# A change to a kernel

A Trainium2 kernel in raw Bass for eight cores. Each change is traced through the code before it is run; then its result is given, and at the end why.

## The inputs

From the reference program:

~~~python
D_MODEL = 1024
BATCH = 8
SEQ = 4096
DEPTH = 2
SSD_EXPAND = 2
SSD_D_INNER = SSD_EXPAND * D_MODEL
SSD_HEAD_DIM = 64
SSD_N_HEADS = SSD_D_INNER // SSD_HEAD_DIM
SSD_N_GROUPS = 8
SSD_HEADS_PER_GROUP = SSD_N_HEADS // SSD_N_GROUPS
SSD_D_STATE = 128
SSD_CONV_WIDTH = 4
SSD_CHUNK = 128
SSD_CONV_DIM = SSD_D_INNER + 2 * SSD_N_GROUPS * SSD_D_STATE
SSD_IN_DIM = SSD_D_INNER + SSD_CONV_DIM + SSD_N_HEADS
ATTN_HEAD_DIM = 64
ATTN_N_Q_HEADS = D_MODEL // ATTN_HEAD_DIM
ATTN_N_KV_HEADS = 4
ATTN_REP = ATTN_N_Q_HEADS // ATTN_N_KV_HEADS
ATTN_WINDOW = 128
ATTN_QKV_DIM = (ATTN_N_Q_HEADS + 2 * ATTN_N_KV_HEADS) * ATTN_HEAD_DIM
D_FF = 4 * D_MODEL
N_MIXERS = 2
N_SSD_LAYERS = (DEPTH + 1) // 2
N_ATTN_LAYERS = DEPTH // 2
NORM_EPS = 1e-6
def setup_inputs(seed: int = 0) -> dict:
    key = jax.random.key(seed)
    ks = jax.random.split(key, 24)
    f32 = jnp.float32
    def normal(k, shape, scale):
        return jax.random.normal(k, shape, f32) * scale
    def gain(k, shape):
        return 1.0 + 0.05 * jax.random.normal(k, shape, f32)
    x = jax.random.normal(ks[0], (BATCH, SEQ, D_MODEL), f32)
    ssd_w_in = normal(ks[1], (N_SSD_LAYERS, D_MODEL, SSD_IN_DIM), D_MODEL ** -0.5)
    ssd_conv_w = normal(ks[2], (N_SSD_LAYERS, SSD_CONV_WIDTH, SSD_CONV_DIM), SSD_CONV_WIDTH ** -0.5)
    ssd_conv_b = normal(ks[3], (N_SSD_LAYERS, SSD_CONV_DIM), 0.02)
    dt0 = jnp.exp(jax.random.uniform(ks[4], (N_SSD_LAYERS, SSD_N_HEADS), f32,
                                     math.log(1e-3), math.log(1e-1)))
    ssd_dt_bias = dt0 + jnp.log(-jnp.expm1(-dt0))
    ssd_a_log = jnp.log(jax.random.uniform(ks[5], (N_SSD_LAYERS, SSD_N_HEADS), f32, 1.0, 16.0))
    ssd_d = gain(ks[6], (N_SSD_LAYERS, SSD_N_HEADS))
    ssd_norm_w = gain(ks[7], (N_SSD_LAYERS, SSD_D_INNER))
    ssd_w_out = normal(ks[8], (N_SSD_LAYERS, SSD_D_INNER, D_MODEL), SSD_D_INNER ** -0.5)
    attn_w_qkv = normal(ks[9], (N_ATTN_LAYERS, D_MODEL, ATTN_QKV_DIM), D_MODEL ** -0.5)
    attn_b_qkv = normal(ks[10], (N_ATTN_LAYERS, ATTN_QKV_DIM), 0.02)
    attn_sinks = normal(ks[11], (N_ATTN_LAYERS, ATTN_N_Q_HEADS), 1.0)
    attn_w_o = normal(ks[12], (N_ATTN_LAYERS, ATTN_N_Q_HEADS * ATTN_HEAD_DIM, D_MODEL),
                      (ATTN_N_Q_HEADS * ATTN_HEAD_DIM) ** -0.5)
    attn_b_o = normal(ks[13], (N_ATTN_LAYERS, D_MODEL), 0.02)
    mlp_w_up = normal(ks[14], (DEPTH, D_MODEL, D_FF), D_MODEL ** -0.5)
    mlp_w_down = normal(ks[15], (DEPTH, D_FF, D_MODEL), D_FF ** -0.5)
    mix_pre_norm = gain(ks[16], (DEPTH, D_MODEL))
    mix_post_norm = gain(ks[17], (DEPTH, D_MODEL))
    ffn_pre_norm = gain(ks[18], (DEPTH, D_MODEL))
    ffn_post_norm = gain(ks[19], (DEPTH, D_MODEL))
    return {
        "x": x,
        "ssd_w_in": ssd_w_in, "ssd_conv_w": ssd_conv_w, "ssd_conv_b": ssd_conv_b,
        "ssd_dt_bias": ssd_dt_bias, "ssd_a_log": ssd_a_log, "ssd_d": ssd_d,
        "ssd_norm_w": ssd_norm_w, "ssd_w_out": ssd_w_out,
        "attn_w_qkv": attn_w_qkv, "attn_b_qkv": attn_b_qkv, "attn_sinks": attn_sinks,
        "attn_w_o": attn_w_o, "attn_b_o": attn_b_o,
        "mlp_w_up": mlp_w_up, "mlp_w_down": mlp_w_down,
        "mix_pre_norm": mix_pre_norm, "mix_post_norm": mix_post_norm,
        "ffn_pre_norm": ffn_pre_norm, "ffn_post_norm": ffn_post_norm,
    }
~~~

## The kernel

This version passes the check below. Parts that the changes do not touch are left out, as marked.

~~~python
import numpy as np
from contextlib import ExitStack
import concourse.bass as bass
import concourse.mybir as mybir
from concourse.bass_utils import run_bass_kernel_spmd
F32, BF16 = mybir.dt.float32, mybir.dt.bfloat16
AF = mybir.ActivationFunctionType
ALU = mybir.AluOpType
AX = mybir.AxisListType
T = 512
NCH = 4
L = 4096
NT = L // T
# ... lines 14 to 16 left out
NITEM = 2 * NT
# ... lines 18 to 44 left out
    def inc(self, ins, key, by=1):
        self.n += by
        self.at[key] = self.n
        ins.then_inc(self.sem, by)
# ... lines 49 to 51 left out
    def wait_ge(self, sem, value):
        pass
# ... lines 54 to 69 left out
    def wait_ge(self, count, key):
        value = 0 if isinstance(self.e, Dry) else count.at[key]
        if value > self.seen.get(count, 0):
            self.seen[count] = value
            self.e.wait_ge(count.sem, value)
# ... lines 75 to 93 left out
def turns(*gens):
    gens = list(gens)
    while gens:
        for g in list(gens):
            try:
                step = next(g)
# ... lines 100 to 103 left out
def build():
# ... lines 105 to 120 left out
    cl_d = nc.dram_tensor("cum_l", [2, 3, 4, 32, 128], BF16, kind="Internal").ap()
    cr_d = nc.dram_tensor("cum_r", [2, 3, 32, T], BF16, kind="Internal").ap()
    with ExitStack() as es:
# ... lines 124 to 173 left out
        ynT = carve([16, T], BF16)
        zs = carve([NCH, 256], BF16)
        xraw = carve([4, T + 8], BF16)
        xcB = carve([3, T], BF16)
        xcC = [carve([T], BF16) for _ in range(2)]
        xbt = carve([NCH, 384], BF16)
        xdt, xw = carve([NCH, 256], BF16), carve([NCH, 256], BF16)
        DI = carve([4, 128], BF16)
        Eb = [carve([T], F32) for _ in range(2)]
        Gm = carve([T], F32)
        MT = carve([4, T], BF16)
        yi = [carve([512], F32) for _ in range(2)]
        yg = carve([NCH, 256], BF16)
        rhsG, lhsG = carve([4 * T], BF16), carve([4 * 128], BF16)
        dc = carve([T], F32)
        csp = carve([3, T], BF16)
        dt_t, cum_t, ecum, dte, ecl, clS = [carve([NCH, 32], F32) for _ in range(6)]
        diagc = carve([NCH, 32], F32)
# ... lines 192 to 196 left out
        Vt = carve([NCH + 1, 256], BF16)
        P4 = [carve([4, 256], BF16) for _ in range(2)]
        PT4 = [carve([1024], BF16) for _ in range(2)]
        ao = [carve([1024], BF16) for _ in range(2)]
# ... lines 201 to 209 left out
        wdt_in, matt_in, ind_in, bo_in = count("wdt_in"), count("matt_in"), count("ind_in"), count("bo_in")
# ... lines 211 to 217 left out
        cs_out = count("cs_out")
        cs_in = [count("cs_in%d" % i) for i in range(2)]
# ... lines 220 to 224 left out
        u_set, ut_set = count("u_set"), count("ut_set")
# ... lines 226 to 229 left out
        xdt_set, xw_set = count("xdt_set"), count("xw_set")
# ... lines 231 to 233 left out
        dt_act, dt_dve, tk_act, tk_dve = count("dt_act"), count("dt_dve"), count("tk_act"), count("tk_dve")
# ... lines 235 to 242 left out
        def units(lane):
            for k in range(NITEM):
                if lane == "A" and k < NT:
                    yield from range(U_SSD, U_SSD + 32)
                    for _ in range(2):
                        yield from range(U_OUT, U_OUT + 8)
                elif lane == "A":
                    yield from range(U_Q, U_Q + 6)
                    for _ in range(2):
                        yield from range(U_O, U_O + 4)
                else:
                    yield from range(U_UP[k // NT], U_UP[k // NT] + 16)
                    for _ in range(2):
                        yield from range(U_DN[k // NT], U_DN[k // NT] + 16)
# ... lines 257 to 265 left out
        def tensor_lanes(e, E):
# ... lines 267 to 276 left out
            def pre_chunk(key, c):
                bk = ps.take(E, "A", ("ut", key, c), (ut_set, (key, c))).bitcast(BF16)
# ... lines 279 to 287 left out
                    yield 3000
            def gemm(lane, job, freed_by, uT, w3, j):
                bk = ps.take(E, lane, job, freed_by)
# ... lines 291 to 297 stand in the diff
                        w3 = weights(lane, 2)
                        for kk in range(2):
                            for c in (2 * pr, 2 * pr + 1):
                                for half in range(2):
                                    if i == 0 and kk == 0:
                                        bk[c, half] = ps.take(E, lane, ("o", lane, item, c, half),
                                                              (post_set, (lane, item, c, half)))
                                        if extra:
# ... lines 306 to 309 left out
                                    m = e.matmul(bk[c, half], src[:, f, c * 128:(c + 1) * 128],
                                                 w3[:, kk, half * 512:(half + 1) * 512],
                                                 start=(f == 0 and not extra), stop=(f == 2 * nu - 1))
                        if i == nu - 1:
# ... lines 314 to 318 left out
                def src_ready(lane, item, f):
                    if lane == "B":
                        E.wait_ge(a_set, (item, f))
                    elif item < NT:
                        E.wait_ge(yt_set, (item, f // 2, f % 2))
                    else:
                        E.wait_ge(at_set, (item, NCH - 1))
# ... lines 326 to 330 left out
                        yield 3000
                for pr in range(2):
                    if pr == 0:
# ... lines 334 to 339 stand in the diff
                yield from post_tail(1)
            def ssd_a(t, g):
                w3 = weights("A", 8)
# ... lines 343 to 387 left out
                for c in range(NCH):
# ... lines 389 to 392 left out
                E.wait_ge(cs_in[g % 2], (t, g))
# ... lines 394 to 400 left out
            def ssd_b(t, g):
# ... lines 402 to 409 left out
                def intra(p):
                    bk = ps.take(E, "A", ("ya", t, g, p), (yi_set, (t, g, p, "sum")))
                    E.wait_ge(xdt_set, (t, g, p))
# ... lines 413 to 442 left out
                for _ in range(3):
                    yield 300
                bk = ps.take(E, "A", ("yt", t, g), (yt_set, (t, g, 1))).bitcast(BF16)
                for jj in range(2):
                    for c in range(NCH):
                        E.wait_ge(yn_set, (t, g, c))
                        m = e.transpose(bk[:, jj * 512 + c * 128:jj * 512 + (c + 1) * 128],
# ... lines 450 to 456 stand in the diff
                for f in range(8):
# ... lines 458 to 466 stand in the diff
                             start=True, stop=True)
                pe.inc(m, ("cl", t))
                bk = ps.take(E, "A", ("tk", t), (tk_dve, (t, "cum")))
                for c in range(NCH):
# ... lines 471 to 481 stand in the diff
                bk = [ps.take(E, "A", ("s", k, gi, i), (p_set, (k, gi, 2 * i + 1))) for i in range(2)]
                E.wait_ge(q_set, (k, 7))
                E.wait_ge(k_set, (k, 1))
# ... lines 485 to 534 left out
            def attention(k):
                E.wait_ge(ut_set, (("a", k), 3))
# ... lines 537 to 563 left out
                yield from project("A", k, aoT, 4, True)
            def lane_a():
                slot_of["A"] = 0
                E.wait_ge(cst_in, 0)
# ... lines 568 to 573 stand in the diff
            def lane_b():
                for m in range(NITEM):
                    slot_of["B"] = m + 1
                    E.wait_ge(ut_set, (("b", m), 3))
# ... lines 578 to 584 left out
                    yield from project("B", m, aT, 16, False)
            return lane_a(), lane_b()
        def scalar_lanes(e, E):
            njunk = [0]
            def square_sum(src, n, scale, accum, key):
# ... lines 590 to 593 left out
                sq_sum.inc(e.activation(junk[i % 2][:, 0:n], src, AF.Square, scale=scale, accum_out=accum), key)
# ... lines 595 to 602 left out
            def pre(k):
                key = ("a", k)
                for s in range(7):
                    if 1 <= s < 5:
# ... lines 607 to 613 stand in the diff
                        yield
                def pair(pr):
                    for _ in range(nu):
                        yield
                def post(pr):
                    E.wait_ge(pe, ("o", lane, item, pr))
                    for cc in range(2):
                        for half in range(2):
                            square_sum(ps.ap(("o", lane, item, 2 * pr + cc, half)), 512, 1.0 / 32.0,
                                       ssp[ln][:, cc, half:half + 1], (lane, item, 2 * pr + cc, half))
                    yield
                    for c in (2 * pr, 2 * pr + 1):
                        if lane == "A":
                            pre_chunk(("b", item), c, hbuf[c % 2], (post_set, (lane, item, c, 1)))
                        yield
                for pr in range(2):
                    if pr == 0:
# ... lines 631 to 636 stand in the diff
            def ssd_a(t, g):
                for j in range(4):
                    if j % 2 == 0:
                        E.wait_ge(pe, ("x", t, g, j))
                        xr_act.inc(e.activation(xraw[:, j, 3:3 + T], ps.ap(("x", t, g, j)), AF.Copy), (t, g, j))
                    yield
                for j in range(4):
                    E.wait_ge(pe, ("cv", t, g, j))
                    col = PC_CONVB + 4 * g + j
                    dst = xcB[:, j, :] if j < 3 else xcC[g % 2]
                    xc_set.inc(e.activation(dst, ps.ap(("cv", t, g, j)), AF.Silu, bias=pcols[:, col:col + 1]), (t, g, j))
                    yield
                for p in range(2):
                    E.wait_ge(pe, ("z", t, g, p))
                    if g or t:
                        E.wait_ge(yg_set, (t, g - 1, p) if g else (t - 1, 7, p))
                    z_set.inc(e.activation(zs[:, 2 * p:2 * p + 2, :], ps.ap(("z", t, g, p)).rearrange("p (c f) -> p c f", c=2),
                                           AF.Silu), (t, g, p))
                    yield
                for p in range(2):
                    if p == 0:
                        E.wait_ge(pe, ("tr", t, g, p))
                        if g or t:
                            E.wait_ge(xdt_set, (t, g - 1, 1) if g else (t - 1, 7, 1))
                        tb = ps.ap(("tr", t, g, p)).bitcast(BF16)
                        xb_act.inc(e.activation(xbt[:, 0:2, :], tb[:, 0:768].rearrange("p (c f) -> p c f", c=2), AF.Copy),
                                   (t, g, p))
                    yield
                yield
                for j in range(4):
                    E.wait_ge(pe, ("R", t, g, j))
                    if j >= 2:
                        E.wait_ge(mt_set, (t, g, j - 2))
                    elif g or t:
                        E.wait_ge(mt_set, (t, g - 1, j + 2) if g else (t - 1, 7, j + 2))
                    e_set.inc(e.activation(Eb[j % 2], ps.ap(("R", t, g, j)), AF.Exp), (t, g, j))
                    yield
# ... lines 674 to 680 left out
            def ssd_b(t, g):
# ... lines 682 to 704 left out
                tb = ps.ap(("yt", t, g)).bitcast(BF16)
                for jj in range(2):
                    col = PC_SNW + 2 * g + jj
# ... lines 708 to 714 stand in the diff
                dt_act.inc(e.activation(dc[0:64, :], ps.ap(("dt", t))[0:64, :], AF.Exp, bias=pcols[0:64, PC_DTB:PC_DTB + 1]),
                           (t, "exp"))
# ... lines 717 to 735 stand in the diff
                if gi >= 2 or k > NT:
                    E.wait_ge(pe, ("pt", k, gi - 2) if gi >= 2 else ("pt", k - 1, gi + 14))
                    E.wait_ge(rden_set, (k, gi - 2, "sum") if gi >= 2 else (k - 1, gi + 14, "sum"))
                for i in range(4):
                    p_set.inc(e.activation(P4[par][:, i, :], ps.ap(("s", k, gi, i // 2))[:, (i % 2) * 256:(i % 2) * 256 + 256],
                                           AF.Exp, bias=negm[par][:, i:i + 1], scale=0.125, accum_out=rsum[par][:, i:i + 1]),
                              (k, gi, i))
                esk_act.inc(e.activation(esk[par], esk[par], AF.Exp), (k, gi))
# ... lines 744 to 762 left out
            def attention(k):
# ... lines 764 to 778 left out
                yield from turns(groups(k), pre(k + 1) if k + 1 < NITEM else iter(()))
                yield from project("A", k, 4)
            def lane_a():
# ... lines 782 to 787 stand in the diff
                for m in range(NITEM):
                    for fc in range(32):
                        E.wait_ge(pe, ("up", m, fc))
# ... lines 791 to 794 left out
                    yield from project("B", m, 16)
# ... lines 796 to 801 left out
        def vector_lanes(e, E):
# ... lines 803 to 805 left out
            def ut_chunk(key, c, uT, norm):
                E.wait_ge(pe, ("ut", key, c))
                w = pcols[:, PC_NW + 8 * norm:PC_NW + 8 * norm + 8].unsqueeze(2).broadcast_to([128, 8, 128])
                ut_set.inc(e.tensor_tensor(uT[:, :, c * 128:(c + 1) * 128],
                                           ps.ap(("ut", key, c)).bitcast(BF16).rearrange("p (f t) -> p f t", f=8), w, ALU.mult),
                           (key, c))
            def pre(k):
                for s in range(7):
                    if 1 <= s < 5:
                        c = s - 1
                        E.wait_ge(h_in[c % 2], ("pre", k, c))
                        u_chunk(("a", k), c, hbuf[c % 2])
# ... lines 818 to 824 stand in the diff
                        yield
                def post_tail(pr):
                    for c in (2 * pr, 2 * pr + 1):
                        if lane == "A":
                            ut_chunk(("b", item), c, uTB, 1 if item < NT else 3)
                        yield
                def residual(pr, cc):
                    c = 2 * pr + cc
                    E.wait_ge(rsp_set, (lane, item, pr))
                    E.wait_ge(wp_in[ln], item // NT)
                    hb = hbuf[2 * ln + cc]
                    for half in range(2):
                        bk = ps.ap(("o", lane, item, c, half))
                        pn_mul.inc(e.scalar_tensor_tensor(bk, bk, rsp[ln][:, cc:cc + 1], wpost[ln][:, half * 512:(half + 1) * 512],
                                                          ALU.mult, ALU.mult), (lane, item, c, half))
                    E.wait_ge(h_in[2 * ln + cc], ("post", lane, item, c))
                    for half in range(2):
                        bk = ps.ap(("o", lane, item, c, half))
                        hs = hb[:, half * 512:(half + 1) * 512]
                        E.wait_ge(pn_mul, (lane, item, c, half))
                        post_set.inc(e.tensor_tensor(hs, bk, hs, ALU.add), (lane, item, c, half))
                for pr in range(2):
                    if pr == 0:
# ... lines 848 to 853 stand in the diff
                    yield
                    residual(pr, 1)
                    if lane == "A":
                        for c in (2 * pr, 2 * pr + 1):
                            u_chunk(("b", item), c, hbuf[c % 2])
                    yield
                yield from post_tail(1)
            def ssd_a(t, g):
# ... lines 862 to 881 left out
                for p in range(2):
                    if p == 1:
                        E.wait_ge(pe, ("tr", t, g, p))
                        if g or t:
                            E.wait_ge(xdt_set, prev + (1,))
# ... lines 887 to 892 left out
                g_set.inc(e.tensor_tensor(Gm.rearrange("p (c t) -> p c t", c=NCH),
                                          ps.ap(("G", t, g)).rearrange("p (c t) -> p c t", c=NCH),
                                          cst[:, C_MASK:C_MASK + 128].unsqueeze(1).broadcast_to([128, NCH, 128]), ALU.mult), (t, g))
# ... lines 896 to 917 left out
            def ssd_b(t, g):
# ... lines 919 to 952 left out
                yield
                E.wait_ge(rsg_set, (t, g))
                for c in range(NCH):
# ... lines 956 to 962 stand in the diff
                    E.wait_ge(yg_set, (t - 1, 7, 0))
                dt_dve.inc(e.tensor_scalar(atmp[32:64, :], dc[32:64, :], nA[32:64, 0:1], None, ALU.mult), (t, "a"))
                E.wait_ge(dt_dve, (t, "a"))
                for c in range(NCH):
                    cs = slice(c * 128, (c + 1) * 128)
                    m = e.tensor_tensor_scan(dc[32:64, cs], ones_f[32:64, :], atmp[32:64, cs], 0.0, ALU.mult, ALU.add)
                dt_dve.inc(m, (t, "cum"))
                E.wait_ge(dt_dve, (t, "cum"))
                dt_dve.inc(e.tensor_copy(csp[32:64, 0, :], dc[32:64, :]), (t, "hi"))
                E.wait_ge(dt_dve, (t, "hi"))
                dt_dve.inc(e.tensor_tensor(atmp[32:64, :], dc[32:64, :], csp[32:64, 0, :], ALU.subtract), (t, "r1"))
                E.wait_ge(dt_dve, (t, "r1"))
                dt_dve.inc(e.tensor_copy(csp[32:64, 1, :], atmp[32:64, :]), (t, "mid"))
                E.wait_ge(dt_dve, (t, "mid"))
                dt_dve.inc(e.tensor_tensor(atmp[32:64, :], atmp[32:64, :], csp[32:64, 1, :], ALU.subtract), (t, "r2"))
                E.wait_ge(dt_dve, (t, "r2"))
                dt_dve.inc(e.tensor_copy(csp[32:64, 2, :], atmp[32:64, :]), (t, "lo"))
                for c in range(NCH):
                    last = c * 128 + 127
                    m = e.tensor_scalar(diagc[32:64, c, :], cst[32:64, C_ID + 32:C_ID + 64], dc[32:64, last:last + 1], None,
# ... lines 983 to 992 stand in the diff
                tk_dve.inc(e.tensor_copy(dt_t, tb[:, :, 0:32]), (t, "dt"))
                tk_dve.inc(e.tensor_copy(cum_t, tb[:, :, 32:64]), (t, "cum"))
                E.wait_ge(tk_dve, (t, "cum"))
                tk_dve.inc(e.tensor_tensor(dte, clS, cum_t, ALU.subtract), (t, "dte"))
# ... lines 997 to 1007 stand in the diff
                if gi >= 2 or k > NT:
                    E.wait_ge(p_set, (k, gi - 2, 3) if gi >= 2 else (k - 1, gi + 14, 3))
                for i in range(2):
                    E.wait_ge(pe, ("s", k, gi, i))
                    mr_set.inc(e.reduce_max(mr[par][:, 2 * i:2 * i + 2],
                                            ps.ap(("s", k, gi, i)).rearrange("p (a b) -> p a b", a=2), AX.X), (k, gi, i))
                E.wait_ge(mr_set, (k, gi, 1))
                nm_set.inc(e.scalar_tensor_tensor(negm[par], mr[par], -0.125, nsink[:, gs], ALU.mult, ALU.min), (k, gi, "m"))
                E.wait_ge(nm_set, (k, gi, "m"))
                nm_set.inc(e.tensor_tensor(esk[par], negm[par], nsink[:, gs], ALU.subtract), (k, gi))
            def groups(k):
                row_max(k, 0)
                yield
                for gi in range(16):
                    par = gi % 2
# ... lines 1023 to 1026 left out
                    pt_set.inc(e.tensor_copy(PT4[par], ps.ap(("pt", k, gi)).bitcast(BF16)), (k, gi))
                    E.wait_ge(esk_act, (k, gi))
                    rden_set.inc(e.tensor_tensor(rden[par], esk[par], rsum[par], ALU.add), (k, gi, "sum"))
                    E.wait_ge(rden_set, (k, gi, "sum"))
                    rden_set.inc(e.reciprocal(rden[par], rden[par]), (k, gi))
# ... lines 1032 to 1037 left out
                    ao_set.inc(e.tensor_tensor(o, ps.ap(("pv", k, gi))[:, 0:256].rearrange("p (h d) -> p h d", h=4),
                                               rden[par].unsqueeze(2).broadcast_to([128, 4, 64]), ALU.mult), (k, gi))
# ... lines 1040 to 1042 left out
            def attention(k):
                if k == NT:
# ... lines 1045 to 1060 left out
                else:
# ... lines 1062 to 1066 left out
                    kv_dve.inc(e.tensor_copy(Vt[:, 0, :], Vt[:, NCH, :]), (k, "V0"))
                for _ in range(10):
# ... lines 1069 to 1077 left out
                yield from project("A", k, 4)
            def lane_a():
# ... lines 1080 to 1084 left out
                E.wait_ge(prep_in, 0)
                E.wait_ge(init_a, "nA")
                init_v.inc(e.tensor_scalar(nsink, prep[:, PR_SINK:PR_SINK + 16], -1.0, None, ALU.mult), "nsink")
                init_v.inc(e.tensor_scalar(nA[0:64, :], nA[0:64, :], -1.0, None, ALU.mult), "nA")
# ... lines 1089 to 1094 stand in the diff
                for m in range(NITEM):
                    for fc in range(32):
                        E.wait_ge(relu_set, (m, fc))
                        a_set.inc(e.tensor_tensor(aT[:, fc, :], rl[fc % 2], ps.ap(("up", m, fc)), ALU.mult), (m, fc))
                        yield
                    yield from project("B", m, 16)
            return lane_a(), lane_b()
        def gpsimd_lanes(e, E):
# ... lines 1103 to 1105 left out
                E.wait_ge(rsa_set, (key, c, "eps"))
                rsa_set.inc(e.tensor_tensor(rsa[:, c:c + 1], ssa[:, c:c + 1], mhalf[:, 0:1], ALU.pow), (key, c))
            def pre(k):
                for s in range(7):
# ... lines 1110 to 1116 stand in the diff
                        yield
                def post_tail(pr):
                    for c in range(2):
                        yield
                for pr in range(2):
                    if pr == 0:
# ... lines 1123 to 1128 stand in the diff
                    rsp_set.inc(e.tensor_tensor(rsp[ln], ssp[ln][:, :, 0], ssp[ln][:, :, 1], ALU.add), key + ("sum",))
                    E.wait_ge(rsp_set, key + ("sum",))
                    rsp_set.inc(e.tensor_scalar(rsp[ln], rsp[ln], EPS, None, ALU.add), key + ("eps",))
                    E.wait_ge(rsp_set, key + ("eps",))
                    rsp_set.inc(e.tensor_tensor(rsp[ln], rsp[ln], mhalf[:, 0:2], ALU.pow), key)
                    yield
                    for c in (2 * pr, 2 * pr + 1):
                        if lane == "A":
                            pre_chunk(("b", item), c)
                        yield
                yield from post_tail(1)
            def ssd_a(t, g):
                for _ in range(10):
                    yield
                cs = slice(4 * g, 4 * g + 4)
                prev = (t, g - 1) if g else (t - 1, 7)
                for p in range(2):
                    E.wait_ge(xb_dve if p else xb_act, (t, g, p))
                    E.wait_ge(tk_dve, (t, "w"))
                    pc = slice(2 * p, 2 * p + 2)
                    src = xbt[:, pc, 0:256].rearrange("p c (h d) -> p c h d", h=4)
                    if g or t:
                        E.wait_ge(pe, ("sn",) + prev + (p,))
                    xw_set.inc(e.tensor_tensor(xw[:, pc, :].rearrange("p c (h d) -> p c h d", h=4), src,
                                               per_head(dte[:, pc, cs], 2), ALU.mult), (t, g, p))
                    if g or t:
                        E.wait_ge(pe, ("ya",) + prev + (p,))
                    xdt_set.inc(e.tensor_tensor(xdt[:, pc, :].rearrange("p c (h d) -> p c h d", h=4), src,
                                                per_head(dt_t[:, pc, cs], 2), ALU.mult), (t, g, p))
                    yield
                for _ in range(5):
                    yield
            def ssd_b(t, g):
                for _ in range(8):
# ... lines 1163 to 1165 left out
                E.wait_ge(rsg_set, (t, g, "eps"))
                if g or t:
                    E.wait_ge(yn_set, (t, g - 1, 3) if g else (t - 1, 7, 3))
# ... lines 1169 to 1185 stand in the diff
                    yield
                    yield
                    if gi % 4 == 1 and gi > 4:
# ... lines 1189 to 1192 left out
            def attention(k):
                for _ in range(12):
                    yield
                yield from turns(groups(k), pre(k + 1) if k + 1 < NITEM else iter(()))
                yield from project("A", k, 4)
            def lane_a():
                wdt_in.inc(e.dma_start(out=wdt.rearrange("p a b -> p (a b)"), in_=wdt_d[:, :]), 0, 16)
                ind_in.inc(e.dma_start(out=rhsG, in_=ind_d[:, 0:2048]), "rhs", 16)
                ind_in.inc(e.dma_start(out=lhsG, in_=ind_d[:, 2048:2560]), 0, 16)
                di_cast.inc(e.dma_start(out=db_d.rearrange("g p f -> (g p) f"), in_=di_d.rearrange("g p f -> (g p) f")), 0, 16)
                matt_in.inc(e.dma_start(out=matt_b, in_=msk_d[:, :]), 0, 16)
# ... lines 1204 to 1209 stand in the diff
                for m in range(NITEM):
                    for fc in range(32):
                        yield
                    yield from project("B", m, 16)
            return lane_a(), lane_b()
        def sync_lanes(e, E):
# ... lines 1216 to 1218 left out
            def stage_rows(lane, item):
                if lane == "A":
                    return (x_d, h_d[0]) if item < NT else (h_d[1], h_d[2])
                return (h_d[0], h_d[1]) if item < NT else (h_d[2], o_d)
            def written(lane, item, c):
                if lane == "A" and item >= NT:
                    E.wait_ge(h_out[2 + c % 2], ("B", item - NT, c))
                elif lane == "B":
                    E.wait_ge(h_out[c % 2], ("A", item, c))
            def pre(k):
                for s in range(7):
                    if s < 4:
# ... lines 1231 to 1235 left out
                        elif k == 1:
                            E.wait_ge(u_set, (("a", 0), s + 2))
                        written("A", k, s)
# ... lines 1239 to 1245 stand in the diff
                    if c >= 2:
                        E.wait_ge(h_out[b], (lane, item, c - 2))
                        if lane == "A":
                            E.wait_ge(u_set, (("b", item), c - 2))
                    elif lane == "A" and item + 1 < NITEM:
                        E.wait_ge(u_set, (("a", item + 1), c + 2))
                    elif item:
                        E.wait_ge(h_out[b], (lane, item - 1, c + 2))
                        if lane == "A":
                            E.wait_ge(u_set, (("b", item - 1), c + 2))
                    written(lane, item, c)
                    h_in[b].inc(e.dma_start(out=hbuf[b], in_=rows(stage_rows(lane, item)[0], item % NT, c)),
                                ("post", lane, item, c), 16)
                def pair(pr):
                    for i in range(nu):
                        if i == nu - 2:
                            fetch(2 * pr)
                            fetch(2 * pr + 1)
                        yield
                def post_tail(pr):
                    for c in range(2):
                        yield
                for pr in range(2):
                    if pr == 0:
# ... lines 1270 to 1275 stand in the diff
                    for c in (2 * pr, 2 * pr + 1):
                        b = 2 * ln + c % 2
                        E.wait_ge(post_set, (lane, item, c, 1))
                        h_out[b].inc(e.dma_start(out=rows(stage_rows(lane, item)[1], item % NT, c), in_=hbuf[b]),
                                     (lane, item, c), 16)
                    yield
                yield from post_tail(1)
# ... lines 1283 to 1289 stand in the diff
                    E.wait_ge(cs_out, t)
                if g >= 2 or t:
                    E.wait_ge(pe, ("R", t, g - 2, 3) if g >= 2 else ("R", t - 1, g + 6, 3))
                cs_in[g % 2].inc(e.dma_start(out=lhsG[p0:p0 + 12, :],
                                             in_=cl_d[par].rearrange("i c h s -> (i c) (h s)")[:, 512 * g:512 * g + 512]),
                                 (t, g, "l"), 16)
# ... lines 1296 to 1301 stand in the diff
                di_in.inc(e.dma_start(out=DI.rearrange("p j q -> p (j q)"), in_=db_d[g]), (t, g), 16)
                for _ in range(8):
                    yield
# ... lines 1305 to 1332 stand in the diff
                    yield
                    yield
                    if gi % 4 == 1 and gi > 4:
# ... lines 1336 to 1339 left out
            def new_post_weights(ln, item):
                if item == NT:
                    E.wait_ge(post_set, ("AB"[ln], NT - 1, 3, 1))
                    wp_in[ln].inc(e.dma_start(out=wpost[ln], in_=wp_d[2 + ln]), 1, 16)
            def attention(k):
                if k == NT:
                    new_post_weights(0, k)
                    E.wait_ge(pe, ("o", "A", NT - 1, 1))
                    E.wait_ge(yn_set, (NT - 1, 7, 3))
                    bo_in.inc(e.dma_start(out=bo_f, in_=bo_d[:, :]), 0, 16)
                for _ in range(12):
                    yield
                yield from turns(groups(k), pre(k + 1) if k + 1 < NITEM else iter(()))
                yield from project("A", k, 4)
            def lane_a():
                cst_in.inc(e.dma_start(out=cst, in_=cst_d[:, :]), 0, 16)
                pcols_in.inc(e.dma_start(out=pcols, in_=pc_d[:, :]), 0, 16)
                prep_in.inc(e.dma_start(out=prep, in_=pr_d[:, :]), 0, 16)
# ... lines 1358 to 1363 stand in the diff
                for m in range(NITEM):
                    for fc in range(32):
                        if fc == 0:
                            new_post_weights(1, m)
                        yield
                    yield from project("B", m, 16)
# ... lines 1370 to 1398 left out
        for lane, steps in zip("AB", tensor_lanes(dry, Engine(dry))):
# ... lines 1400 to 1405 left out
        for lane in "AB":
# ... lines 1407 to 1413 left out
        order = [lane for _, lane, _ in sorted(timed)]
        def run(lanes):
            a, b = lanes
            for i, lane in enumerate(order):
                now[0] = i
                next(a if lane == "A" else b)
                yield i
            for g in (a, b):
                for _ in g:
                    raise AssertionError("steps left over")
        def tensor_program(e):
# ... lines 1425 to 1427 left out
            for _ in run(tensor_lanes(e, E)):
                pass
        def scalar_program(e):
            for _ in run(scalar_lanes(e, Engine(e))):
                pass
        def vector_program(e):
            for _ in run(vector_lanes(e, Engine(e))):
# ... lines 1435 to 1458 left out
        counts = [c for c in (*back_out["A"], *back_out["B"], di_cast, cst_in, pcols_in, prep_in, wdt_in, matt_in, ind_in, bo_in, *wp_in, *wA_in, *wB_in, *cA_in, *cB_in,
                              *h_in, *h_out, cs_out, *cs_in, di_in, pe, init_v, init_a, init_p, ssa_set, sq_sum,
                              rsa_set, rsp_set, rsg_set, u_set, ut_set, pn_mul, post_set, relu_set, a_set, z_set, xr_act, xr_dve, xc_set,
                              xb_act, xb_dve, xdt_set, xw_set, g_set, e_set, mt_set, yi_set, s_dve, sb_set, yg_set, yn_set,
                              yt_set, dt_act, dt_dve, tk_act, tk_dve, q_set, k_set, kv_dve, mr_set, nm_set, p_set, pt_set,
# ... lines 1464 to 1584 left out
~~~

## The check

Each version is built for the chip and then run in the instruction-level simulator with its race detector on. The run must end, and the outputs must be finite and agree with the reference within bounds. A version can fail by a data race, a semaphore race, a deadlock, NaN or inf, wrong values, a read of memory that it has not written, or a refusal by the build. The simulator fills memory that was never written with NaN and refuses most reads of bytes that still belong to an earlier tile. The race detector takes semaphore waits and drains, with what follows from them, as order. Queue order serves between TensorE's matmuls and transposes, except in the row-tile case below; on another engine it does not order a compute instruction's write after an earlier compute instruction's read, whatever the distance. It also counts as data races, when nothing orders them, two engines on one PSUM bank and 32-partition quadrant, reads included; two matmuls from different row tiles of one tiling mode into one bank and quadrant; and two Pool instructions in which different Q7 cores both read or both write the same 16 partitions, the cores being counted from each operand's start partition. A wait on an engine's compute instruction covers its earlier compute instructions. Most reads of SBUF or PSUM bytes last written under another tensor's name are refused, padding included.

## Change 1, to the kernel above

~~~diff
--- before.py
+++ after.py
@@ -291,7 +291,7 @@
                 for f in range(8):
                     m = e.matmul(bk, w3[:, f, j * 128:(j + 1) * 128], uT[:, f, :], start=(f == 0), stop=(f == 7))
                 pe.inc(m, job)
-            def project(lane, item, src, nu, extra):
+            def project(lane, item, src, nu, extra, between=()):
                 def pair(pr):
                     bk = {}
                     for i in range(nu):
@@ -334,6 +334,7 @@
                         yield from pair(0)
                     else:
                         yield from post_tail(0)
+                        yield from between
                         yield from pair(1)
                     for _ in range(3):
                         yield 4500
@@ -450,7 +451,7 @@
                                         yg[:, c, jj * 128:(jj + 1) * 128], ident_b)
                 pe.inc(m, ("yt", t, g))
                 yield
-            def ssd(t):
+            def dt_product(t):
                 E.wait_ge(ut_set, (("a", t), 3))
                 E.wait_ge(wdt_in, 0)
                 bk = ps.take(E, "A", ("dt", t), (dt_act, (t, "exp")))
@@ -458,9 +459,7 @@
                     m = e.matmul(bk[0:64, :], wdt[:, f, :], uTA[:, f, :], start=(f == 0), stop=(f == 7))
                 pe.inc(m, ("dt", t))
                 yield
-                a0 = ssd_a(t, 0)
-                for _ in range(8):
-                    yield next(a0)
+            def dt_turned(t):
                 bk = ps.take(E, "A", ("cl", t), (tk_dve, (t, "clS")))
                 E.wait_ge(dt_dve, (t, "diag"))
                 m = e.matmul(bk[:, 0:128], ones_f[32:64, :], diagc[32:64, :, :].rearrange("p a b -> p (a b)"),
@@ -471,11 +470,20 @@
                     m = e.transpose(bk[:, c * 128:(c + 1) * 128], dc[:, c * 128:(c + 1) * 128], cst[:, C_ID:C_ID + 128])
                 pe.inc(m, ("tk", t))
                 yield
+            def ssd(t):
+                E.wait_ge(ut_set, (("a", t), 3))
+                a0 = ssd_a(t, 0)
+                if t == 0:
+                    for _ in range(3):
+                        yield next(a0)
+                    yield from dt_turned(0)
                 yield from a0
                 for g in range(7):
                     yield from turns(ssd_a(t, g + 1), ssd_b(t, g))
                 yield from turns(ssd_b(t, 7), pre(t + 1))
-                yield from project("A", t, ynT, 8, False)
+                if t + 1 < NT:
+                    yield from dt_product(t + 1)
+                yield from project("A", t, ynT, 8, False, dt_turned(t + 1) if t + 1 < NT else ())
             def scores(k, gi):
                 c, kc, jp = gi // 4, gi % 4 // 2, gi % 2
                 mo = 256 if k == NT and c == 0 else 0
@@ -568,6 +576,7 @@
                 E.wait_ge(init_v, "zeros")
                 E.wait_ge(ind_in, 0)
                 yield from pre(0)
+                yield from dt_product(0)
                 for k in range(NITEM):
                     slot_of["A"] = k
                     yield from (ssd(k) if k < NT else attention(k))
@@ -607,7 +616,7 @@
                         c = s - 1
                         pre_chunk(key, c, hbuf[c % 2], (h_in[c % 2], ("pre", k, c)))
                     yield
-            def project(lane, item, nu):
+            def project(lane, item, nu, between=()):
                 ln = "AB".index(lane)
                 def post_tail(pr):
                     for c in (2 * pr, 2 * pr + 1):
@@ -631,6 +640,7 @@
                         yield from pair(0)
                     else:
                         yield from post_tail(0)
+                        yield from between
                         yield from pair(1)
                     yield from post(pr)
                 yield from post_tail(1)
@@ -708,7 +718,7 @@
                     yt_set.inc(e.activation(ynT[:, 2 * g + jj, :], tb[:, jj * 512:(jj + 1) * 512], AF.Identity,
                                             scale=pcols[:, col:col + 1]), (t, g, jj))
                 yield
-            def ssd(t):
+            def dt_product(t):
                 E.wait_ge(pe, ("dt", t))
                 if t:
                     E.wait_ge(cs_out, t - 1)
@@ -717,19 +727,25 @@
                 E.wait_ge(dt_act, (t, "exp"))
                 dt_act.inc(e.activation(dc[0:64, :], dc[0:64, :], AF.Ln, bias=1.0), (t, "ln"))
                 yield
-                a0 = ssd_a(t, 0)
-                for _ in range(8):
-                    yield next(a0)
+            def dt_turned(t):
                 E.wait_ge(tk_dve, (t, "dte"))
                 tk_act.inc(e.activation(ecum, cum_t, AF.Exp), (t, "ecum"))
                 tk_act.inc(e.activation(ecl, clS, AF.Exp), (t, "ecl"))
                 tk_act.inc(e.activation(dte, dte, AF.Exp), (t, "dte"))
                 yield
+            def ssd(t):
+                a0 = ssd_a(t, 0)
+                if t == 0:
+                    for _ in range(3):
+                        yield next(a0)
+                    yield from dt_turned(0)
                 yield from a0
                 for g in range(7):
                     yield from turns(ssd_a(t, g + 1), ssd_b(t, g))
                 yield from turns(ssd_b(t, 7), pre(t + 1))
-                yield from project("A", t, 8)
+                if t + 1 < NT:
+                    yield from dt_product(t + 1)
+                yield from project("A", t, 8, dt_turned(t + 1) if t + 1 < NT else ())
             def softmax(k, gi):
                 par = gi % 2
                 E.wait_ge(nm_set, (k, gi))
@@ -782,6 +798,7 @@
                 E.wait_ge(pcols_in, 0)
                 init_a.inc(e.activation(nA[0:64, :], pcols[0:64, PC_ALOG:PC_ALOG + 1], AF.Exp), "nA")
                 yield from pre(0)
+                yield from dt_product(0)
                 for k in range(NITEM):
                     yield from (ssd(k) if k < NT else attention(k))
             def lane_b():
@@ -818,7 +835,7 @@
                     if s >= 3:
                         ut_chunk(("a", k), s - 3, uTA, 0 if k < NT else 2)
                     yield
-            def project(lane, item, nu):
+            def project(lane, item, nu, between=()):
                 ln = "AB".index(lane)
                 def pair(pr):
                     for _ in range(nu):
@@ -848,6 +865,7 @@
                         yield from pair(0)
                     else:
                         yield from post_tail(0)
+                        yield from between
                         yield from pair(1)
                     yield
                     residual(pr, 0)
@@ -956,7 +974,7 @@
                     yn_set.inc(e.tensor_scalar(yg[:, c, :], yg[:, c, :], rsg[:, c:c + 1], None, ALU.mult), (t, g, c))
                 yield
                 yield
-            def ssd(t):
+            def dt_product(t):
                 E.wait_ge(dt_act, (t, "ln"))
                 E.wait_ge(init_v, "nA")
                 if t:
@@ -983,10 +1001,10 @@
                                         ALU.mult)
                 dt_dve.inc(m, (t, "diag"))
                 yield
-                a0 = ssd_a(t, 0)
-                for _ in range(8):
-                    yield next(a0)
+            def dt_turned(t):
                 E.wait_ge(pe, ("cl", t))
+                if t:
+                    E.wait_ge(xdt_set, (t - 1, 7, 1))
                 tk_dve.inc(e.tensor_copy(clS.rearrange("p c h -> p (c h)"), ps.ap(("cl", t))[:, 0:128]), (t, "clS"))
                 E.wait_ge(pe, ("tk", t))
                 tb = ps.ap(("tk", t)).rearrange("p (c h) -> p c h", c=NCH)
@@ -997,11 +1015,19 @@
                 E.wait_ge(tk_act, (t, "dte"))
                 tk_dve.inc(e.tensor_tensor(dte, dte, dt_t, ALU.mult), (t, "w"))
                 yield
+            def ssd(t):
+                a0 = ssd_a(t, 0)
+                if t == 0:
+                    for _ in range(3):
+                        yield next(a0)
+                    yield from dt_turned(0)
                 yield from a0
                 for g in range(7):
                     yield from turns(ssd_a(t, g + 1), ssd_b(t, g))
                 yield from turns(ssd_b(t, 7), pre(t + 1))
-                yield from project("A", t, 8)
+                if t + 1 < NT:
+                    yield from dt_product(t + 1)
+                yield from project("A", t, 8, dt_turned(t + 1) if t + 1 < NT else ())
             def row_max(k, gi):
                 par = gi % 2
                 gs = slice(4 * gi % 16, 4 * gi % 16 + 4)
@@ -1089,6 +1115,7 @@
                 E.wait_ge(init_v, "nA")
                 E.wait_ge(pcols_in, 0)
                 yield from pre(0)
+                yield from dt_product(0)
                 for k in range(NITEM):
                     yield from (ssd(k) if k < NT else attention(k))
             def lane_b():
@@ -1110,7 +1137,7 @@
                     if 1 <= s < 5:
                         pre_chunk(("a", k), s - 1)
                     yield
-            def project(lane, item, nu):
+            def project(lane, item, nu, between=()):
                 ln = "AB".index(lane)
                 def pair(pr):
                     for _ in range(nu):
@@ -1123,6 +1150,7 @@
                         yield from pair(0)
                     else:
                         yield from post_tail(0)
+                        yield from between
                         yield from pair(1)
                     key = (lane, item, pr)
                     E.wait_ge(sq_sum, (lane, item, 2 * pr + 1, 1))
@@ -1169,17 +1197,23 @@
                 rsg_set.inc(e.tensor_tensor(rsg, ssg, mhalf, ALU.pow), (t, g))
                 for _ in range(3):
                     yield
+            def dt_product(t):
+                yield
+            def dt_turned(t):
+                yield
             def ssd(t):
-                yield
                 a0 = ssd_a(t, 0)
-                for _ in range(8):
-                    yield next(a0)
-                yield
+                if t == 0:
+                    for _ in range(3):
+                        yield next(a0)
+                    yield from dt_turned(0)
                 yield from a0
                 for g in range(7):
                     yield from turns(ssd_a(t, g + 1), ssd_b(t, g))
                 yield from turns(ssd_b(t, 7), pre(t + 1))
-                yield from project("A", t, 8)
+                if t + 1 < NT:
+                    yield from dt_product(t + 1)
+                yield from project("A", t, 8, dt_turned(t + 1) if t + 1 < NT else ())
             def groups(k):
                 yield
                 for gi in range(16):
@@ -1204,6 +1238,7 @@
                 init_p.inc(e.memset(mhalf, -0.5), 0)
                 E.wait_ge(init_p, 0)
                 yield from pre(0)
+                yield from dt_product(0)
                 for k in range(NITEM):
                     yield from (ssd(k) if k < NT else attention(k))
             def lane_b():
@@ -1239,7 +1274,7 @@
                         h_in[s % 2].inc(e.dma_start(out=hbuf[s % 2], in_=rows(stage_rows("A", k)[0], k % NT, s)),
                                         ("pre", k, s), 16)
                     yield
-            def project(lane, item, nu):
+            def project(lane, item, nu, between=()):
                 ln = "AB".index(lane)
                 def fetch(c):
                     b = 2 * ln + c % 2
@@ -1270,6 +1305,7 @@
                         yield from pair(0)
                     else:
                         yield from post_tail(0)
+                        yield from between
                         yield from pair(1)
                     yield
                     yield
@@ -1283,7 +1319,8 @@
             def ssd_a(t, g):
                 p0 = 64 * (g % 2)
                 par = t % 2
-                for _ in range(9):
+                late = 0 if g else 4
+                for _ in range(late):
                     yield
                 if g == 0:
                     E.wait_ge(ind_in, 0)
@@ -1296,6 +1333,8 @@
                 cs_in[g % 2].inc(e.dma_start(out=rhsG[p0 + 12:p0 + 15, :],
                                              in_=cr_d[par].rearrange("i h s -> i (h s)")[:, 4 * T * g:4 * T * g + 4 * T]),
                                  (t, g), 16)
+                for _ in range(9 - late):
+                    yield
                 if g or t:
                     E.wait_ge(pe, ("ya", t, g - 1, 1) if g else ("ya", t - 1, 7, 1))
                 E.wait_ge(di_cast, 0)
@@ -1305,28 +1344,31 @@
             def ssd_b(t, g):
                 for _ in range(11):
                     yield
+            def dt_product(t):
+                yield
+            def dt_turned(t):
+                par = t % 2
+                E.wait_ge(dt_dve, (t, "lo"))
+                if t >= 2:
+                    E.wait_ge(cs_in[1], (t - 2, 7))
+                for s in range(3):
+                    cs_out.inc(e.dma_start(out=cl_d[par, s].rearrange("c h s -> h c s"),
+                                           in_=csp[32:64, s, :].rearrange("p (c s) -> p c s", c=NCH)), (t, "l", s), 16)
+                cs_out.inc(e.dma_start(out=cr_d[par].rearrange("i h s -> h i s"), in_=csp[32:64, :, :]), t, 16)
+                yield
             def ssd(t):
-                par = t % 2
+                a0 = ssd_a(t, 0)
                 if t == 0:
-                    E.wait_ge(ind_in, 0)
-                yield
-                a0 = ssd_a(t, 0)
-                for i in range(8):
-                    if i == 3:
-                        E.wait_ge(dt_dve, (t, "lo"))
-                        if t >= 2:
-                            E.wait_ge(cs_in[1], (t - 2, 7))
-                        for s in range(3):
-                            cs_out.inc(e.dma_start(out=cl_d[par, s].rearrange("c h s -> h c s"),
-                                                   in_=csp[32:64, s, :].rearrange("p (c s) -> p c s", c=NCH)), (t, "l", s), 16)
-                        cs_out.inc(e.dma_start(out=cr_d[par].rearrange("i h s -> h i s"), in_=csp[32:64, :, :]), t, 16)
-                    yield next(a0)
-                yield
+                    for _ in range(3):
+                        yield next(a0)
+                    yield from dt_turned(0)
                 yield from a0
                 for g in range(7):
                     yield from turns(ssd_a(t, g + 1), ssd_b(t, g))
                 yield from turns(ssd_b(t, 7), pre(t + 1))
-                yield from project("A", t, 8)
+                if t + 1 < NT:
+                    yield from dt_product(t + 1)
+                yield from project("A", t, 8, dt_turned(t + 1) if t + 1 < NT else ())
             def groups(k):
                 yield
                 for gi in range(16):
@@ -1358,6 +1400,7 @@
                 for ln in range(2):
                     wp_in[ln].inc(e.dma_start(out=wpost[ln], in_=wp_d[ln]), 0, 16)
                 yield from pre(0)
+                yield from dt_product(0)
                 for k in range(NITEM):
                     yield from (ssd(k) if k < NT else attention(k))
             def lane_b():
~~~

### Trace

1. The hunks, in the diff's order.
   - Tensor: `project` gains `between`, run at `pr == 1` after `post_tail(0)` and before `pair(1)`. `ssd` is split into `dt_product` (bank "dt", reads `wdt`, `uTA`) and `dt_turned` (banks "cl", "tk", reads `diagc`, `dc`). Item 0 runs `dt_turned(0)` after 3 steps of `ssd_a(0, 0)`; later items run the product before the previous `project` and the turn inside it. `lane_a` gains `dt_product(0)`.
   - Scalar: the same split; Exp/Ln into `dc`, and Exp into `ecum`, `ecl`, `dte`.
   - Vector: the same split; `atmp`, `dc`, `csp`, `diagc` in the product, `clS`, `dt_t`, `cum_t`, `dte` in the turn, with a new wait on `xdt_set (t - 1, 7, 1)`.
   - Gpsimd: empty steps only.
   - Sync: `ssd_a` issues the `cs_in` loads after `late` steps (4 for g = 0, else 0) instead of 9. The `cs_out` stores move into `dt_turned`. The `ind_in` wait at the top of `ssd` goes.

2. Do the five programs still yield equally often? `run` raises if steps are left over. `dt_product` has one bare `yield` on tensor, scalar, vector, gpsimd and sync. `dt_turned` also has one on each; the tensor "cl" and "tk" work shares one step. At t = 0 each engine takes 3 from `a0`, 1 from the turn, then the rest. For t = 1 to 7 each takes the product after the last `turns`, and the turn between `post_tail(0)` and `pair(1)`. At t = NT-1 = 7 `between` is `()`. Sync `ssd_a` yields 4 + 5 + 8 = 17 at g = 0 and 0 + 9 + 8 = 17 otherwise, as before. The counts match.

3. Can the tensor bank takes deadlock? In `project(A, 0)`, up to `post_tail(1)`, the order is four "o" banks, two "ut" banks, "cl", "tk", four "o" banks. Each occupant is freed by a key that an earlier step writes: "o" by `post_set`, issued by `residual` before `post_tail(0)`; "ut" by `ut_set` in vector `post_tail(0)`; "cl" by `(tk_dve, (t, "clS"))`; "tk" by `(tk_dve, (t, "cum"))`, both in vector `dt_turned`, which precedes `residual(1, ...)`. Bank "dt" is freed by `(dt_act, (t, "exp"))` in the scalar product. The number of lane A banks is left out, but all engines follow one step order, and with the writers named above every awaited key likely lies at the same or an earlier step. Within the turn step the chain is linear: PE "cl", "tk"; vector "clS", "dt", "cum", "dte"; scalar "dte"; vector "w".

4. Does `dt_product(t + 1)` read a finished `uTA`? It keeps `E.wait_ge(ut_set, (("a", t), 3))` for its own t, and `pre(t + 1)` has run in the preceding `turns`. The wait that the new `ssd(t)` repeats is redundant. The operands themselves are unchanged.

5. Is `dc` overwritten too early? Scalar Exp for t = 1 waits `pe ("dt", 1)`. On the tensor queue that follows `("tk", 0)`, whose transposes read `dc`. The wait covers those reads. Vector readers of `dc` at t = 0 end with `(0, "diag")`, which PE awaited before "cl", so they are covered transitively.

6. `csp` is read by the `cs_out` stores. Scalar keeps `if t: E.wait_ge(cs_out, t - 1)` before Exp; vector waits `dt_act (t, "ln")` before it writes `csp`. For t = 1 the four stores of t = 0 amount to 64 and the wait is for 64; stores of t = 1 are issued only after `dt_dve (1, "lo")`, downstream of that wait. No other increment can meet it. The Trainium skill's DMA page says only a full count means the data has landed; each such wait takes the total of all four.

7. `diagc` for t = 1 is written after `dt_act (1, "ln")`, hence after `pe ("dt", 1)`, hence after the "cl" matmul of t = 0 on PE. `atmp` keeps `E.wait_ge(yg_set, (t - 1, 7, 0))`; `ssd_b(t - 1, 7)` has run by then, so the key is due earlier. The carving of `atmp` is left out, so its overlay cannot be examined.

8. The turn of t = 1 now overwrites tables during `project(A, 0)`. Are all group 7 readers done? Gpsimd reads `dte` for `xw` and `dt_t` for `xdt`. Vector now has `E.wait_ge(xdt_set, (t - 1, 7, 1))` ahead of its first table write; the xw of p = 1 is issued before that xdt, and a wait covers earlier ones. Closed for `dt_t` and `dte`.

9. `ecum` and `ecl` are written by scalar after `tk_dve (1, "dte")`. Any vector reads of them in `ssd_b(0, 7)` precede that instruction on vector and are covered. Were scalar itself a reader (its `ssd_b` is partly left out), vector's wait on `dt_act (1, "ln")`, later than those reads on scalar, carries them into `tk_dve (1, "dte")`. `clS` and `cum_t` were last read by scalar Exp at t = 0 and by vector's "dte"; vector waited `tk_act (0, "dte")`, which itself waited on `tk_dve (0, "dte")`, so both are ordered before the new writes.

10. Sync, t = 0: three steps of `a0` fall inside the four `late` yields, then `dt_turned(0)` issues `cs_out`, then `a0` yields once more and reaches `E.wait_ge(ind_in, 0)` and `E.wait_ge(cs_out, t)`. The stores precede the wait on the queue, so sync does not wait on itself. The removed `ind_in` wait protected nothing in the stores, which touch `csp`, `cl_d` and `cr_d`; before any write to `lhsG` or `rhsG` it still stands.

11. Earlier `cs_in` loads, middle trip t = 2, g = 3: slot 1, partitions from 64, gated by `("R", 2, 1, 3)`, the last reader of that slot. At g = 0, t = 2 the gate is `("R", 1, 6, 3)`; at g = 1 it is `("R", 1, 7, 3)`. Group g - 1, perhaps still running, uses the other 64-partition half. Could increments of `cs_in[1]` from (t, 3) meet the wait of PE for (t, 1)? They are issued after R(t, 1, 3), which PE issues after that wait.

12. DRAM parity: `dt_turned(2)`, in `project(A, 1)`, overwrites `cl_d[0]`, last read for t = 0. It waits `cs_in[1], (0, 7)`; slot 0's (0, 6) loads were awaited by PE before R(0, 6), and sync has since waited on later R keys. The loads of t = 1 use `cl_d[1]`. Likewise `cr_d`.

13. First trip start-up: `dt_product(0)` stands after `pre(0)`; scalar has waited `pcols_in`, vector keeps `init_v "nA"`, tensor keeps `wdt_in` and has waited `init_v "zeros"` and `ind_in`. No new name is read before its writer.

14. Attention is reached with no turn pending, since product and turn stop at t = 7. The riskiest new access is the overwriting of `dte` and `dt_t` in the middle of the previous projection; the new `xdt_set (t - 1, 7, 1)` wait closes it. Remaining doubt lies in the unseen overlay of `atmp` and the unseen bank pool. No fault follows from the printed lines, so the forecast is a pass.

Verdict before the run: it passes the check (chance of passing: 87 in 100).

### Result

The version passed the check.

## Why change 1 passed

A near version deadlocked:

~~~text
DeadlockException: Deadlock detected!
simulate(): machine quiescent with 5 timeline(s) still parked — deadlock:
  Core 0: SP waits for an instruction of its own.
  Core 0: SP is stuck at I-48799 (EventSemaphore, just before kernel.py:1330): cs_out (Sem148) is 0 and must be >= 64. SP I-48805 (DMACopy, kernel.py:1355) would add 16, but comes 6 instructions after this wait, on the same engine; 31 more instructions would add to it.
  Core 0: ACT is stuck at I-30299 (EventSemaphore, just before kernel.py:682): pe (Sem152) is 20 and must be >= 21. PE I-216 (Matmult, kernel.py:398) would add 1, but comes 2 instructions after I-214, where PE is stuck; 3523 more instructions would add to it.
[cut]
~~~

From that version to this one:

~~~diff
--- before.py
+++ after.py
@@ -475,5 +475,5 @@
                 a0 = ssd_a(t, 0)
                 if t == 0:
-                    for _ in range(8):
+                    for _ in range(3):
                         yield next(a0)
                     yield from dt_turned(0)
@@ -737,5 +737,5 @@
                 a0 = ssd_a(t, 0)
                 if t == 0:
-                    for _ in range(8):
+                    for _ in range(3):
                         yield next(a0)
                     yield from dt_turned(0)
@@ -1019,5 +1019,5 @@
                 a0 = ssd_a(t, 0)
                 if t == 0:
-                    for _ in range(8):
+                    for _ in range(3):
                         yield next(a0)
                     yield from dt_turned(0)
@@ -1205,5 +1205,5 @@
                 a0 = ssd_a(t, 0)
                 if t == 0:
-                    for _ in range(8):
+                    for _ in range(3):
                         yield next(a0)
                     yield from dt_turned(0)
@@ -1360,5 +1360,5 @@
                 a0 = ssd_a(t, 0)
                 if t == 0:
-                    for _ in range(8):
+                    for _ in range(3):
                         yield next(a0)
                     yield from dt_turned(0)
~~~

The weakest place is SP's queue at the first trip. In `ssd_a(0, 0)` SP runs `late = 0 if g else 4` empty steps, then `E.wait_ge(cs_out, t)`. The only instructions that raise `cs_out` are the four stores in `dt_turned`, issued by SP itself. The queue runs in program order, so the stores must be issued before the wait. With `for _ in range(3):` the first three `next(a0)` stop inside the four `late` yields. `yield from dt_turned(0)` then issues 3 × 16 + 16 = 64, the fourth step is empty, and the fifth reaches the wait.

With `range(8)` the fifth of eight steps reaches the wait before `dt_turned(0)` is traced. The message says so: SP is stuck at I-48799 with `cs_out` at 0 and 64 required, and I-48805, which would add 16, comes 6 instructions later on the same engine. Its 31 further increments make 32 with that one, 8 items of four stores. ACT's wait on `pe` follows from PE being stuck at I-214, likely on `cs_in`; the message cuts that off. The deciding rule comes from the code and the message: an engine cannot pass a wait whose only increments stand behind it on its own queue.

For later items `dt_turned(t + 1)` runs inside `project`, ahead of that item's `ssd_a`.

On a chip. No chip run of this version is shown, and a pass in the simulator leaves that open.

The trace in hindsight. The forecast was right. Step 10 decided it: it counted three steps against four `late` yields and placed the stores ahead of `E.wait_ge(cs_out, t)`, the order the near version broke. Step 14 ranked the `dte` and `dt_t` overwrite as riskiest; the near run bears on step 10's place instead and does not test the `xdt_set` wait. Step 3 rested on an unseen bank pool, step 7 on the unseen carving of `atmp`, step 9 partly on unseen `ssd_b` lines. The pass settles those doubts for the simulator, without saying which line does it.

To carry over. When one generator's steps are interleaved with another's on the same engine, count the `yield`s up to each wait whose increments that same engine issues, and check that the instructions meant to satisfy it are traced before that step on that queue.
